# A change to a kernel

A Trainium2 kernel in raw Bass. Each change is traced through the code before it is run; then its result is given, and at the end why.

## The inputs

From the reference program:

~~~python
D_MODEL = 1024
BATCH = 1
SEQ = 256
DEPTH = 2
MIX_WIDTH = D_MODEL
HEAD_DIM = 64
ATTN_WIDTH = D_MODEL // 2
N_Q_HEADS = ATTN_WIDTH // HEAD_DIM
N_KV_HEADS = N_Q_HEADS // 4
KV_WIDTH = N_KV_HEADS * HEAD_DIM
WINDOW = 128
BLOCK = 128
ROPE_THETA = 500000.0
ROPE_DIM = HEAD_DIM // 4
CONV_WIDTH = D_MODEL // 4
CONV_K = 3
POOL_WIDTH = D_MODEL // 4
POOL_WINDOWS = (2, 4, 8, 16)
POOL_GROUP = POOL_WIDTH // len(POOL_WINDOWS)
IN_WIDTH = ATTN_WIDTH + 2 * KV_WIDTH + 3 * CONV_WIDTH + POOL_WIDTH
IN_SPLITS = (ATTN_WIDTH,
             ATTN_WIDTH + KV_WIDTH,
             ATTN_WIDTH + 2 * KV_WIDTH,
             ATTN_WIDTH + 2 * KV_WIDTH + CONV_WIDTH,
             ATTN_WIDTH + 2 * KV_WIDTH + 2 * CONV_WIDTH,
             ATTN_WIDTH + 2 * KV_WIDTH + 3 * CONV_WIDTH)
PEER_HEADS = 8
PEER_NKEYS = 128
PEER_EXPERTS = PEER_NKEYS * PEER_NKEYS
PEER_QDIM = 256
PEER_TOPK = 16
PEER_CHUNK = 128
EPS = 1e-6
MASK_VALUE = -1e30
DEPTH_2 = 1
MIX_WIDTH_2 = D_MODEL
def setup_inputs(seed=0):
    out = dict(first_inputs(seed))
    for name, value in second_inputs(seed + 1).items():
        if name != "x":
            out[name + "_2"] = value
    return out
def setup_inputs(seed=0):
    import zlib
    import numpy as np
    out = dict(_drawn_inputs(seed))
    spreads = {}
    factors = {'norm1_g': 3.465,
     'norm2_g': 3.67,
     'q_norm_g': 8.0,
     'k_norm_g': 8.0,
     'attn_sink': 8.0,
     'mix_norm_w_2': 2.824,
     's5_lambda_re_2': 64.0,
     's5_lambda_im_2': 37.752,
     's5_log_dt_2': 38.032,
     's5_b_re_2': 52.384,
     's5_b_im_2': 52.056,
     's5_c_re_2': 54.224,
     's5_c_im_2': 52.008,
     'ssd_conv_b_2': 6.32,
     'ssd_d_2': 168.807,
     'ssd_norm_w_2': 4.289,
     'xa_norm_w_2': 8.0,
     'mem_norm_w_2': 8.0,
     'ffn_norm_w_2': 4.759,
     'ffn_conv_b_2': 33.946,
     'final_norm_w_2': 21.977}
    for name, (base, spread) in spreads.items():
        noise = np.random.default_rng([zlib.crc32(name.encode()), seed]).standard_normal(out[name].shape)
        drawn = base * np.exp(spread * noise) if base else spread * noise
        out[name] = __import__('jax').numpy.asarray(drawn.astype(out[name].dtype))
    for name, factor in factors.items():
        out[name] = (out[name] * factor).astype(out[name].dtype)
    return out
~~~

## The kernel

This version passes the check below. Parts that the changes do not touch are left out, as marked.

~~~python
import math
from contextlib import ExitStack
import concourse.bass as bass
from concourse import mybir
ALU = mybir.AluOpType
ACT = mybir.ActivationFunctionType
F32 = mybir.dt.float32
F32R = mybir.dt.float32r
I32 = mybir.dt.int32
U32 = mybir.dt.uint32
AX_X = mybir.AxisListType.X
P = 128
T = 256
TT = T // P
D = 1024
KD = D // P
DEPTH = 2
EPS = 1e-6
NEG = -1e30
SLOTS = 8
HIGHS = 4
U_PARAMS, N_PARAMS = 0, 2
U_ADA, N_ADA = 2, 16
U_IN, N_IN = 18, 14
U_ADB, N_ADB = 32, 32
U_OUT, N_OUT = 64, 8
U_WQ, N_WQ = 72, 16
U_EXP, N_EXP = 88, 256
PER_LAYER = U_EXP + N_EXP
# ... lines 30 to 39 left out
L_N1, L_N2, L_BADA, L_QG, L_KG, L_CONV, L_PSC, L_SINK = 0, 8, 16, 64, 65, 66, 72, 74
L_COLS = 90
# ... lines 42 to 47 left out
W_CW, W_CB, W_SN, W_SD, W_UD = _cols(56), _cols(14), _cols(6), _cols(6), _cols(2)
W_FW, W_FB = _cols(66), _cols(22)
W_LR, W_LI, W_DT = _cols(8), _cols(8), _cols(8)
W_DTB, W_ALOG = _cols(12), _cols(12)
W_COLS = _at
_at = 0
C_ID, C_ONE, C_BLK, C_ROT, C_TRI, C_CAUS = (_cols(128) for _ in range(6))
# ... lines 55 to 60 stand in the diff
    if i < 2 * AHEAD:
        return i if i < 2 else 2 * i - 2 - i % 2
    if i < 4 * AHEAD - 2:
        return 4 * ((i - 2 * AHEAD) // 2) + 4 + i % 2
    return i
def layer_stream(layer):
    first = layer * PER_LAYER
    parts = [("params", U_PARAMS, N_PARAMS), ("ada", U_ADA, N_ADA), ("in", U_IN, N_IN),
             ("adb", U_ADB, N_ADB - HOISTED), ("out", U_OUT, N_OUT), ("wq", U_WQ, N_WQ)]
# ... lines 70 to 77 stand in the diff
def hoisted_units(layer):
    own = [(layer * PER_LAYER + U_ADB + i, 16 + i) for i in range(N_ADB - HOISTED, N_ADB)]
    after = (layer + 1) * PER_LAYER
    rest = [(after + U_ADA + i, i) for i in range(N_ADA)] + [(after + U_ADB + i, 16 + i) for i in range(N_ADB - HOISTED)]
    return own + rest if layer + 1 < DEPTH else own
PLACES = [layer_stream(layer) for layer in range(DEPTH)]
STREAM = [u for units, _ in PLACES for u in units] + list(range(BASE2, UNITS))
STARTS = [sum(len(units) for units, _ in PLACES[:n]) for n in range(DEPTH + 1)]
# ... lines 86 to 88 left out
    def mark(self, ins, name):
        self.n[name] = self.n.get(name, 0) + 1
        ins.then_inc(self.sems(name), 1)
# ... lines 92 to 94 left out
    def wait(self, name, value):
        self.eng.wait_ge(self.sems(name), value)
def program(nc, wstream, consts, mixconst, crow, xT, memT, pos, vec2, s5b, s5c, wglu, wdt, out):
    ctx = ExitStack()
    with ctx:
        def sb(name, shape, dt=F32):
            return ctx.enter_context(nc.sbuf_tensor(name, shape, dt))
        def two(name, shape):
            at = -(-nc.sbuf_base // 32) * 32
# ... lines 104 to 107 left out
        def rounded(at, *shape):
            return nc.alloc_sbuf_tensor_at(f"part_at_{at}", [P, *shape], F32R, offset=arena_at + 4 * at)[:, :, :]
        RING, RING_LO = two("ring", [P, SLOTS, D])
        H, H_LO = two("normed", [P, KD, T])
        WK, WK_LO = two("work", [P, 2, D])
        HOT = nc.alloc_sbuf_tensor_at("one_hots", [P, HIGHS, D], F32, offset=-(-nc.sbuf_base // 32) * 32)
        RING_HI = sb("ring_hi", [P, HIGHS, D], F32R)
        H32 = WK[:, :, :].rearrange("p a (k t) -> p (a k) t", t=T)
        STAGE = HOT[:, HIGHS - 1, :].rearrange("p (s c) -> p s c", s=2)
        H_HI = sb("normed_hi", [P, KD, T], F32R)
        X = sb("residual", [P, KD, T])
        CST = sb("consts_sb", [P, C_COLS])
        LV = sb("layer_vectors", [P, L_COLS])
        PK = sb("pool_and_keys", [P, 512])
        MOD = sb("modulation", [P, 48])
# ... lines 123 to 128 stand in the diff
        CROW_KEPT = nc.dram_tensor("c_row_kept", (P, D), F32, kind="Internal").ap()
        RAW = [PK[:, 0:512], RS[:, 0:2, :].rearrange("p a t -> p (a t)"), J[:, 0:2, :].rearrange("p a t -> p (a t)")]
        loaded = [ctx.enter_context(nc.semaphore(f"loaded{i}")) for i in range(SLOTS)]
        units_used = ctx.enter_context(nc.semaphore("units_used"))
        pool_of = [ctx.enter_context(nc.semaphore(f"stage{i}")) for i in range(120)]
        named = {}
        def S(name):
            if name not in named:
                named[name] = pool_of[len(named)]
            return named[name]
# ... lines 139 to 144 left out
        def col(t, c):
            return t[:, c:c + 1]
        ident = CST[:, C_ID:C_ID + P]
        ones = CST[:, C_ONE:C_ONE + P]
        blk64 = CST[:, C_BLK:C_BLK + P]
        rot = CST[:, C_ROT:C_ROT + P]
# ... lines 151 to 155 left out
        class Arena:
# ... lines 157 to 172 left out
            def split(self, *shape):
# ... lines 174 to 177 left out
        def stream(sp, base, u0, u1):
            for n in range(base + u0, base + u1):
                sp.wait_ge(units_used, n - (SLOTS - 1))
                sp.dma_start(RING[:, n % SLOTS, :], wstream[STREAM[n]]).then_inc(loaded[n % SLOTS], 16)
        def arrived(eng, base, u):
            eng.wait_ge(loaded[u % SLOTS], base * (16 // SLOTS) + 16 * (u // SLOTS + 1))
        def used(base, u):
            return base + (u + 1)
        class Tiles:
            def __init__(self):
                self.n = 0
            def bank(self, pe):
                return self.bank_after(pe, "bank_emptied")
            def bank_after(self, pe, emptied):
                if self.n >= 4:
                    pe.wait_ge(S(emptied), self.n - 3)
                self.n += 1
                return 2 + (self.n - 1) % 4
            def linear(self, pe, base, u0, n, hi, lo, s0):
                for i in range(n):
                    b = self.bank(pe)
                    pe.wait_ge(S("split"), s0 + i + 1)
                    unit_product(pe, PS[:, b, 0:T], u0 + i, hi, lo).then_inc(units_used, 1)
        def parts_of(u):
            return RING_HI[:, u % HIGHS, :], RING_LO[:, u % SLOTS, :]
        def unit_product(pe, dst, u, hi, lo):
            w_hi, w_lo = parts_of(u)
            for k in range(KD):
                o = slice(k * P, (k + 1) * P)
                pe.matmul(dst, w_hi[:, o], hi[:, k, :], start=(k == 0), stop=False)
                pe.matmul(dst, w_hi[:, o], lo[:, k, :], start=False, stop=False)
                mm = pe.matmul(dst, w_lo[:, o], hi[:, k, :], start=False, stop=(k == KD - 1))
            return mm
# ... lines 211 to 219 left out
        def split_high(act, base, u, fresh):
            arrived(act.eng, base, u)
            if not fresh:
                act.eng.wait_ge(units_used, base + (u - HIGHS + 1))
# ... lines 224 to 228 left out
        def operand_high(act, hi, full, n, ready, name):
            for k in range(n):
                act.wait(ready, k + 1)
# ... lines 232 to 236 left out
        class Drain:
            def __init__(self, eng):
                self.eng, self.n = eng, 0
            def __call__(self):
                self.n += 1
                return 2 + (self.n - 1) % 4
        def norm_squares(act, src, sq, name):
            act(nc.scalar.activation(sq, src, ACT.Square), name + "_squares")
        def norm_sum(pe, sq, n, name, bank=1):
# ... lines 246 to 249 left out
        def norm_inverse(v, width, name, bank=1):
# ... lines 251 to 284 left out
        with nc.Block() as block:
            @block.sync
            def _(sp):
                sp.dma_start(CST[:, :], consts).then_inc(S("inputs"), 16)
                sp.dma_start(X[:, :, :], xT).then_inc(S("inputs"), 16)
                sp.dma_start(posi, pos).then_inc(S("inputs"), 16)
                for u in range(SLOTS):
                    sp.dma_start(RING[:, u, :], wstream[STREAM[u]]).then_inc(loaded[u], 16)
# ... lines 293 to 298 stand in the diff
                reduce_angle(v, red, ang, tmp)
                quarter_turn(v, red2, red, tmp)
            @block.scalar
            def _(sc):
                act = Steps(sc, S)
                act.wait("angle", 10)
                act(sc.activation(COSSIN[:, 0, :], red2, ACT.Sin), "tables")
                act(sc.activation(COSSIN[:, 1, :], red, ACT.Sin), "tables")
        end_of_block()
        at = {}
        for layer in range(DEPTH):
            base = STARTS[layer]
            place = PLACES[layer][1]
            S_ADA, S_IN, S_ADB, S_OUT, S_WQ, S_EXP = (place[n] for n in ("ada", "in", "adb", "out", "wq", "exp"))
            S_END = S_EXP + N_EXP
            a = Arena()
            CROW = a(D)
            MASK = a(512)
# ... lines 317 to 323 stand in the diff
            VP = a(2, 2, P)
            CU = a(2, T + 2)
            CY = a(2, T)
# ... lines 327 to 343 stand in the diff
                def _(pool):
                    pool.memset(VP, 0.0).then_inc(S("cleared"), 1)
                    pool.memset(CU, 0.0).then_inc(S("cleared"), 1)
                    pool.memset(PU, 0.0).then_inc(S("cleared"), 1)
                @block.tensor
                def _(pe):
# ... lines 350 to 408 stand in the diff
                    arrived(sc, base, 0)
                    sc.activation(LV[:, :], RING[:, 0, 0:L_COLS], ACT.Copy).then_inc(units_used, 1)
                    arrived(sc, base, 1)
                    sc.activation(PK[:, :], RING[:, 1, 0:512], ACT.Copy).then_inc(units_used, 1)
                    norm_squares(act, X[:, :, :], SQ, "n1")
                    norm_root(act, "n1")
                    if layer == 0:
                        act.wait("c_row", 16)
                        act(sc.activation(CROW, CROW, ACT.Silu), "c_act")
# ... lines 418 to 447 stand in the diff
                def _(dve):
                    v = Steps(dve, S)
                    dve.wait_ge(units_used, base + N_PARAMS)
# ... lines 451 to 469 stand in the diff
                    for i in range(HIGHS):
# ... lines 471 to 517 stand in the diff
                        v(dve.tensor_scalar(CY[:, i, :], CU[:, i, 0:T], w[0], None, ALU.mult), "conv")
# ... lines 519 to 525 stand in the diff
                        hi = T + 16 - lo
                        v(dve.tensor_tensor(dst[:, :, lo:hi], src[:, :, lo - m:hi - m], src[:, :, lo + n:hi + n],
                                            ALU.add), "pool")
                    for g, src in enumerate((P2, P4, P8, P16)):
# ... lines 530 to 575 stand in the diff
            Q = a(16, T)
            KS = a(32, P)
            V16 = a(32, 16)
            I16 = a(32, 16, dt=U32)
# ... lines 580 to 594 left out
            with nc.Block() as block:
                @block.sync
                def _(sp):
                    stream(sp, base, S_WQ + SLOTS, S_EXP)
                    def spill(p):
                        sp.wait_ge(S("ahead_gelu"), p + 1)
                        sp.dma_start(SPILL[layer, p], STAGE[:, p % 2, :]).then_inc(S(f"spilled{p % 2}"), 16)
# ... lines 602 to 606 left out
                    for q in range(2):
                        sp.wait_ge(S(f"spilled{q}"), 16 * (AHEAD // 2))
                @block.tensor
                def _(pe):
# ... lines 611 to 613 left out
                    def keys(h):
# ... lines 615 to 617 left out
                        for m in range(4):
                            tt, half = m // 2, m % 2
# ... lines 620 to 622 left out
                    for h in range(8):
                        for i in (2 * h, 2 * h + 1):
                            b = tiles.bank_after(pe, "q_copied")
                            pe.wait_ge(S("split"), i + 1)
                            unit_product(pe, PS[:, b, 0:T], S_WQ + i, H_HI, H_LO).then_inc(units_used, 1)
# ... lines 628 to 631 left out
                    def ahead():
                        for p in range(AHEAD):
                            if p >= 2:
                                pe.wait_ge(S("ahead_gelu"), p - 1)
                            for e in range(2):
                                u = S_EXP + 2 * p + e
                                arrived(pe, base, u)
                                for k in range(KD):
# ... lines 640 to 642 left out
                                    if k == KD - 1:
                                        mm.then_inc(units_used, 1)
                                    yield
                    first = ahead()
# ... lines 647 to 667 left out
                def _(sc):
# ... lines 669 to 674 left out
                    nxt = Drain(sc)
# ... lines 676 to 679 left out
                    for i in range(N_WQ):
                        sc.wait_ge(units_used, used(base, S_WQ + i))
# ... lines 682 to 688 left out
                    def ahead_gelu(p):
                        sc.wait_ge(units_used, used(base, S_EXP + 2 * p + 1))
# ... lines 691 to 792 left out
            with nc.Block() as block:
# ... lines 794 to 799 left out
                def _(sp):
                    def reload(p):
                        if p >= 3:
                            sp.wait_ge(S("weighted"), p - 2)
# ... lines 804 to 894 left out
                def _(dve):
                    def low(i, r):
                        dve.wait_ge(S("high"), r * SLOTS + (i + 1 - V0))
                        dve.tensor_tensor(RING_LO[:, i % SLOTS, :], RING[:, i % SLOTS, :],
                                          RING_HI[:, i % HIGHS, :].bitcast(F32), ALU.subtract).then_inc(S("split"), 1)
# ... lines 900 to 966 left out
        base = STARTS[DEPTH]
# ... lines 968 to 977 left out
        there, a.at = a.at, here
        SYQ = a(6, T)
        mix_at = a.at
        MIX = a(8, T)
        a.at = max(a.at, there)
# ... lines 983 to 988 left out
        there, a.at = a.at, here
        SQ = a(KD, T)
        a.at = there
# ... lines 992 to 1005 left out
        MIX_LO = rounded(mix_at, 8, T)
        with nc.Block() as block:
# ... lines 1008 to 1079 left out
                pe.wait_ge(S("bank_emptied"), tiles.n)
# ... lines 1081 to 1105 left out
            def _(sc):
# ... lines 1107 to 1121 left out
                nxt = Drain(sc)
# ... lines 1123 to 1144 left out
                for i in range(14):
                    act.wait("convolved", i + 1)
                    act.mark(sc.activation(XC[:, i, :], XC[:, i, :], ACT.Silu,
                                           bias=V2[:, W_CB + i:W_CB + i + 1]), "xbc")
# ... lines 1149 to 1165 left out
            def _(dve):
# ... lines 1167 to 1242 left out
                nxt = Drain(dve)
# ... lines 1244 to 1275 left out
                v(dve.tensor_copy(LAST, PS[:, b, 24:48].rearrange("p (a b) -> p a b", a=2)), "bank_emptied")
# ... lines 1277 to 1301 left out
                    v(dve.tensor_copy(CB[:, g, :], PS[:, nxt(), 0:384]), "bank_emptied")
# ... lines 1303 to 1341 left out
                v.mark(dve.tensor_copy(MIX_HI2[:, 2:8, :], MIX[:, 2:8, :]), "mix_low")
# ... lines 1343 to 1357 left out
                    v.mark(dve.tensor_tensor(X[:, i, :], PS[:, nxt(), 0:T], X[:, i, :], ALU.add), "bank_emptied")
# ... lines 1359 to 1361 left out
        a.at = keep
        MEM = a(8, T)
        MN, MN_LO, MN_HI = a.split(8, T)
        SQ, SQ2 = a(8, T), a(8, T)
# ... lines 1366 to 1369 left out
        MX, NMX, SUM = a(8), a(8), a(8)
        PTX = a(4, 2, T)
        with nc.Block() as block:
# ... lines 1373 to 1425 left out
            def _(sc):
# ... lines 1427 to 1436 left out
                nxt = Drain(sc)
# ... lines 1438 to 1448 left out
                for h in range(4):
                    act.wait("maxed", h + 1)
                    for qt in range(TT):
                        i = 2 * h + qt
                        act.mark(sc.activation(EX[:, i, :], PS[:, h % 2, qt * T:(qt + 1) * T], ACT.Exp,
                                               bias=NMX[:, i:i + 1], scale=1.0 / 16, accum_out=SUM[:, i:i + 1]), "exps")
# ... lines 1455 to 1460 left out
            def _(dve):
# ... lines 1462 to 1483 left out
                nxt = Drain(dve)
# ... lines 1485 to 1488 left out
                    v(dve.tensor_copy(PTX[:, h, :, :].rearrange("p a b -> p (a b)"), PS[:, nxt(), :]), "bank_emptied")
                for c in range(8):
                    v.wait("attended", c + 1)
                    v(dve.tensor_copy(OX[:, c, :], PS[:, nxt(), 0:T]), "bank_emptied")
# ... lines 1493 to 1497 left out
                    v.mark(dve.tensor_tensor(X[:, i, :], PS[:, nxt(), 0:T], X[:, i, :], ALU.add), "bank_emptied")
# ... lines 1499 to 1501 left out
        a.at = keep
        SQ = a(KD, T)
# ... lines 1504 to 1506 left out
        with nc.Block() as block:
# ... lines 1508 to 1543 left out
            def _(sc):
# ... lines 1545 to 1551 left out
                for f in range(N_FF):
# ... lines 1553 to 1557 left out
                    act(sc.activation(CV[:, f % 2, :], CV[:, f % 2, :], ACT.Silu,
                                      bias=V2[:, W_FB + f:W_FB + f + 1]), "silu")
# ... lines 1560 to 1622 left out
    for qt in range(TT):
# ... lines 1624 to 1634 left out
def kernel(**inputs):
# ... lines 1636 to 1647 left out
    for l in range(DEPTH):
# ... lines 1649 to 1653 left out
        pv[:, L_QG] = np.tile(g["q_norm_g"][l], 2)
# ... lines 1655 to 1664 left out
        ada = g["w_ada"][l].T.reshape(N_ADA + N_ADB, P, D)
# ... lines 1666 to 1699 left out
    for at, name in ((W_MIX, "mix_norm_w_2"), (W_XA, "xa_norm_w_2"), (W_MEM, "mem_norm_w_2"),
                     (W_FFN, "ffn_norm_w_2"), (W_SN, "ssd_norm_w_2"), (W_CB, "ssd_conv_b_2"),
                     (W_UD, "s5_d_2"), (W_FB, "ffn_conv_b_2")):
# ... lines 1703 to 1739 left out
~~~

## The check

Each version is built for the chip and then run in the instruction-level simulator with its race detector on. The run must end, and the outputs must be finite and agree with the reference within bounds. A version can fail by a data race, a semaphore race, a deadlock, NaN or inf, wrong values, a read of memory that it has not written, or a refusal by the build. The simulator fills memory that was never written with NaN and refuses most reads of bytes that still belong to an earlier tile.

## Change 1, to the kernel above

~~~diff
--- before.py
+++ after.py
@@ -55,6 +55,7 @@
 C_IOTA, C_I16, C_INV = _cols(128), _cols(16), _cols(1)
 C_COLS = _at
 C_MASK, C_CNT = 0, 512
+IN_ORDER = (4, 0, 1, 2, 3) + tuple(range(5, N_IN))
 HOISTED = 8
 HOIST_AT = 14
 def expert_unit(i):
@@ -70,8 +71,9 @@
     units, place = [], {}
     for name, u, n in parts:
         place[name] = len(units)
-        if layer == 0 or name not in ("ada", "adb"):
-            units += range(first + u, first + u + n)
+        order = IN_ORDER if name == "in" else range(n)
+        if name != "adb" and (layer == 0 or name != "ada"):
+            units += [first + u + i for i in order]
     place["exp"] = len(units)
     units += [first + U_EXP + expert_unit(i) for i in range(N_EXP)]
     return units, place
@@ -123,6 +125,7 @@
         S1G = sb("scale_gain", [P, 16])
         RS = sb("rstd", [P, 3, T])
         COSSIN = sb("rope", [P, 2, T])
+        EPS_COL = sb("eps", [P, 1])[:, :]
         J = sb("routes", [P, 3, T])
         PS = ctx.enter_context(nc.psum_tensor("banks", [P, 8, 512], F32))
         SPILL = nc.dram_tensor("spill", (DEPTH, AHEAD, P, 512), F32, kind="Internal").ap()
@@ -293,6 +296,7 @@
             @block.vector
             def _(dve):
                 v = Steps(dve, S)
+                v.mark(dve.memset(EPS_COL, EPS), "eps")
                 v.wait("inputs", 48)
                 v(dve.tensor_copy(posf, posi), "pos")
                 v(dve.tensor_scalar(ang, posf, invf, None, ALU.mult), "pos")
@@ -317,7 +321,8 @@
             INV_CNT = a(2, T)
             Z = a(14, T)
             SQ = a(KD, T)
-            QSQ, QVAR, QN, QR, QT = (a(5, T) for _ in range(5))
+            QSQ, QSTD, QN, QR = (a(5, T) for _ in range(4))
+            QT = a(2, T)
             SC = a(16, T)
             MX, NMX, ESK, SUM = a(16), a(16), a(16), a(16)
             PT = a(8, 2, T)
@@ -327,17 +332,36 @@
             PU, P2, P4, P8, P16 = (a(2, T + 16) for _ in range(5))
             PL = a(2, T)
             MIX, MIX_LO, MIX_HI = a.split(8, T)
+            late = a(D)
+            ADB = [SQ[:, 0:4, :].rearrange("p a b -> p (a b)"), SQ[:, 4:8, :].rearrange("p a b -> p (a b)"), late]
+            N_LATE = N_ADB - HOISTED if layer == 0 else 0
             with nc.Block() as block:
                 @block.sync
                 def _(sp):
                     if layer == 0:
                         sp.dma_start(CROW, crow).then_inc(S("c_row"), 16)
                     sp.dma_start(AR[:, D:2 * D], mixconst).then_inc(S("mix_consts"), 16)
+                    def late_unit(k):
+                        if k < N_LATE:
+                            if k >= 3:
+                                sp.wait_ge(S("modulated"), k - 2)
+                            sp.dma_start(ADB[k % 3], wstream[layer * PER_LAYER + U_ADB + k])\
+                                .then_inc(S(f"late{k % 3}"), 16)
                     if layer == 0:
                         stream(sp, base, SLOTS, S_IN)
                         sp.wait_ge(S("c_act"), 1)
                         sp.dma_start(CROW_KEPT, CROW).then_inc(S("c_row_kept"), 16)
-                    stream(sp, base, max(SLOTS, S_IN if layer == 0 else 0), S_WQ + SLOTS)
+                    stream(sp, base, max(SLOTS, S_IN if layer == 0 else 0), S_OUT + 4)
+                    sp.wait_ge(S("n1_sum"), 1)
+                    for k in range(3):
+                        late_unit(k)
+                    stream(sp, base, S_OUT + 4, S_OUT + 8)
+                    for k in range(3, 8):
+                        late_unit(k)
+                    for i in range(N_OUT):
+                        stream(sp, base, S_WQ + i, S_WQ + i + 1)
+                        late_unit(8 + 2 * i)
+                        late_unit(9 + 2 * i)
                     if layer == 0:
                         sp.wait_ge(S("c_row_kept"), 16)
                 @block.gpsimd
@@ -350,59 +374,104 @@
                     pe.wait_ge(units_used, base + N_PARAMS)
                     norm_sum(pe, SQ, KD, "n1")
                     pe.wait_ge(S("h_low"), KD)
-                    tiles = Tiles()
-                    tiles.linear(pe, base, S_IN, N_IN, H_HI, H_LO, 0)
-                    pe.wait_ge(S("qk_squares"), 1)
-                    for i in range(5):
-                        b = tiles.bank(pe)
-                        pe.matmul(PS[:, b, 0:T], blk64, QSQ[:, i, :], start=True, stop=True)\
+                    def unit(i):
+                        if i >= 4:
+                            pe.wait_ge(S("z_copied"), i - 3)
+                        pe.wait_ge(S("split"), i + 1)
+                        unit_product(pe, PS[:, 2 + i % 4, 0:T], S_IN + i, H_HI, H_LO).then_inc(units_used, 1)
+                    def qk_sum(i):
+                        pe.wait_ge(S("qk_squares"), i + 1)
+                        if i >= 2:
+                            pe.wait_ge(S("qk_std"), i - 1)
+                        pe.matmul(PS[:, 6 - 6 * (i % 2), 0:T], blk64, QSQ[:, i, :], start=True, stop=True)\
                             .then_inc(S("qk_sums"), 1)
-                    pe.wait_ge(S("qk_normed"), 2)
-                    for i in range(5):
-                        b = tiles.bank(pe)
-                        pe.matmul(PS[:, b, 0:T], rot, QN[:, i, :], start=True, stop=True)\
+                    def rotate(i):
+                        pe.wait_ge(S("qk_normed"), i + 1)
+                        if i == 1:
+                            pe.wait_ge(S("qk_std"), 5)
+                        if i >= 2:
+                            pe.wait_ge(S("rot_taken"), i - 1)
+                        pe.matmul(PS[:, 7 - i % 2, 0:T], rot, QN[:, i, :], start=True, stop=True)\
                             .then_inc(S("qk_rotated"), 1)
-                    b = tiles.bank(pe)
-                    for kt in range(TT):
-                        mm = pe.transpose(PS[:, b, kt * P:(kt + 1) * P], Z[:, 5, kt * P:(kt + 1) * P], ident)
-                    mm.then_inc(S("v_turned"), 1)
-                    pe.wait_ge(S("qk_roped"), 1)
-                    for hh in range(8):
+                    def turn_values():
+                        pe.wait_ge(S("z_copied"), 6)
+                        for kt in range(TT):
+                            mm = pe.transpose(PS[:, 1, kt * P:(kt + 1) * P], Z[:, 5, kt * P:(kt + 1) * P], ident)
+                        mm.then_inc(S("v_turned"), 1)
+                    def score(hh):
                         j, half = hh // 2, hh % 2
                         rows = slice(64 * half, 64 * half + 64)
-                        b = tiles.bank(pe)
+                        pe.wait_ge(S("qk_roped"), j + 2)
+                        if hh == 0:
+                            pe.wait_ge(S("qk_std"), 5)
+                        if hh == 1:
+                            pe.wait_ge(S("v_padded"), 2)
+                        if hh >= 2:
+                            pe.wait_ge(S("score_taken"), hh - 1)
                         for qt in range(TT):
-                            mm = pe.matmul(PS[:, b, qt * T:(qt + 1) * T], QR[rows, j, qt * P:(qt + 1) * P],
-                                           QR[rows, 4, :], start=True, stop=True)
+                            mm = pe.matmul(PS[:, hh % 2, qt * T:(qt + 1) * T], QR[rows, j + 1, qt * P:(qt + 1) * P],
+                                           QR[rows, 0, :], start=True, stop=True)
                         mm.then_inc(S("scored"), 1)
-                    pe.wait_ge(S("pooled"), 1)
-                    for i in range(2):
-                        b = tiles.bank(pe)
-                        pe.matmul(PS[:, b, 0:T], PK[:, i * P:(i + 1) * P], PL[:, i, :], start=True, stop=True)\
-                            .then_inc(S("pool_mixed"), 1)
-                    at["pool"] = tiles.n
-                    pe.wait_ge(S("probs"), 1)
-                    for hh in range(8):
-                        b = tiles.bank(pe)
+                    unit(0)
+                    for i in range(5):
+                        unit(i + 1)
+                        qk_sum(i)
+                    unit(6)
+                    turn_values()
+                    rotate(0)
+                    for i in range(1, 5):
+                        unit(6 + i)
+                        rotate(i)
+                    for i in range(3):
+                        unit(11 + i)
+                        score(2 * i)
+                        score(2 * i + 1)
+                    score(6)
+                    score(7)
+                    def turn_probs(hh):
+                        pe.wait_ge(S("probs"), hh // 4 + 1)
+                        if hh < 4:
+                            pe.wait_ge(S("z_copied"), N_IN)
+                        else:
+                            pe.wait_ge(S("probs_taken"), hh - 3)
                         for kt in range(TT):
                             for qt in range(TT):
-                                mm = pe.transpose(PS[:, b, kt * T + qt * P:kt * T + (qt + 1) * P],
+                                mm = pe.transpose(PS[:, 2 + hh % 4, kt * T + qt * P:kt * T + (qt + 1) * P],
                                                   SC[:, 2 * hh + qt, kt * P:(kt + 1) * P], ident)
                         mm.then_inc(S("probs_turned"), 1)
-                    at["attended"] = tiles.n
-                    pe.wait_ge(S("v_padded"), 1)
-                    pe.wait_ge(S("bank_emptied"), tiles.n)
-                    for j in range(4):
-                        b = tiles.bank(pe)
+                    def attend(j):
+                        pe.wait_ge(S("probs_taken"), 2 * j + 2)
+                        if j < 2:
+                            pe.wait_ge(S("score_taken"), 8)
+                        else:
+                            pe.wait_ge(S("mix_low"), j - 1)
                         for n in range(4):
                             half, kt = n // 2, n % 2
-                            mm = pe.matmul(PS[:, b, 0:T], VP[:, kt, half, :], PT[:, 2 * j + half, kt, :],
+                            mm = pe.matmul(PS[:, j % 2, 0:T], VP[:, kt, half, :], PT[:, 2 * j + half, kt, :],
                                            start=(n == 0), stop=(n == 3))
                         mm.then_inc(S("attended"), 1)
-                    pe.wait_ge(S("conv_mixed"), 2)
-                    pe.wait_ge(S("bank_emptied"), tiles.n)
-                    pe.wait_ge(S("mix_low"), 5)
-                    tiles.linear(pe, base, S_OUT, N_OUT, MIX_HI, MIX_LO, N_IN)
+                    for hh in range(4):
+                        turn_probs(hh)
+                    pe.wait_ge(S("pooled"), 1)
+                    pe.wait_ge(S("qk_std"), 5)
+                    pe.wait_ge(S("rot_taken"), 5)
+                    for i in range(2):
+                        pe.matmul(PS[:, 6 + i, 0:T], PK[:, i * P:(i + 1) * P], PL[:, i, :], start=True, stop=True)\
+                            .then_inc(S("pool_mixed"), 1)
+                    attend(0)
+                    attend(1)
+                    for hh in range(4, 8):
+                        turn_probs(hh)
+                    attend(2)
+                    attend(3)
+                    pe.wait_ge(S("mix_low"), 8)
+                    for i in range(N_OUT):
+                        if i < 4:
+                            pe.wait_ge(S("probs_taken"), 5 + i)
+                        else:
+                            pe.wait_ge(S("x_mixed"), i - 3)
+                        pe.wait_ge(S("split"), N_IN + i + 1)
+                        unit_product(pe, PS[:, 2 + i % 4, 0:T], S_OUT + i, MIX_HI, MIX_LO).then_inc(units_used, 1)
                 @block.scalar
                 def _(sc):
                     act = Steps(sc, S)
@@ -418,30 +487,56 @@
                     for i in range(HIGHS):
                         split_high(act, base, S_IN + i, True)
                     operand_high(act, H_HI, H, KD, "n1_applied", "h_high")
-                    nxt = Drain(sc)
+                    def standard(i):
+                        act.wait("qk_sums", i + 1)
+                        act.mark(sc.activation(QSTD[:, i, :], PS[:, 6 - 6 * (i % 2), 0:T], ACT.Sqrt,
+                                               bias=EPS_COL, scale=1.0 / 64), "qk_std")
                     for i in range(N_IN):
                         sc.wait_ge(units_used, used(base, S_IN + i))
-                        b = nxt()
-                        act.mark(sc.activation(Z[:, i, :], PS[:, b, 0:T], ACT.Copy), "bank_emptied")
+                        if i < 5:
+                            act.mark(sc.activation(QSQ[:, i, :], PS[:, 2 + i % 4, 0:T], ACT.Square), "qk_squares")
+                        act.mark(sc.activation(Z[:, i, :], PS[:, 2 + i % 4, 0:T], ACT.Copy), "z_copied")
                         if i + HIGHS < N_IN:
                             split_high(act, base, S_IN + i + HIGHS, False)
-                    act.wait("bank_emptied", N_IN)
-                    act(sc.activation(QSQ, Z[:, 0:5, :], ACT.Square), "qk_squares")
-                    act.wait("qk_inverse", 1)
-                    act(sc.activation(QVAR, QVAR, ACT.Sqrt), "qk_rstd")
-                    act.wait("maxes", 2)
-                    act(sc.activation(ESK, ESK, ACT.Exp), "sink_exp")
-                    for i in range(16):
-                        act.mark(sc.activation(SC[:, i, :], SC[:, i, :], ACT.Exp, bias=NMX[:, i:i + 1],
-                                               accum_out=SUM[:, i:i + 1]), "exps")
+                        if 2 <= i < 7:
+                            standard(i - 2)
+                        if i == 7:
+                            act.wait("v_turned", 1)
+                            act.wait("cleared", 3)
+                            vt = PS[:, 1, 0:T].rearrange("p (k h d) -> p k h d", k=2, h=2)
+                            act.mark(sc.activation(VP[:, :, 0, 0:64], vt[:, :, 0, :], ACT.Copy), "v_padded")
+                            act.mark(sc.activation(VP[:, :, 1, 64:128], vt[:, :, 1, :], ACT.Copy), "v_padded")
+                    def exponentials(g):
+                        act.wait("maxes", 2 * g + 2)
+                        act.mark(sc.activation(ESK[:, 8 * g:8 * g + 8], ESK[:, 8 * g:8 * g + 8], ACT.Exp), "sink_exp")
+                        for i in range(8 * g, 8 * g + 8):
+                            act.mark(sc.activation(SC[:, i, :], SC[:, i, :], ACT.Exp, bias=NMX[:, i:i + 1],
+                                                   accum_out=SUM[:, i:i + 1]), "exps")
+                    exponentials(0)
+                    exponentials(1)
                     for i in range(HIGHS):
                         split_high(act, base, S_OUT + i, False)
+                    def probs_copy(hh):
+                        act.wait("probs_turned", hh + 1)
+                        act.mark(sc.activation(PT[:, hh, :, :].rearrange("p a b -> p (a b)"), PS[:, 2 + hh % 4, :],
+                                               ACT.Copy), "probs_taken")
+                    def attended_high(j):
+                        act.wait("attended", j + 1)
+                        act.mark(sc.activation(MIX_HI[:, j, :], PS[:, j % 2, 0:T], ACT.Copy), "mix_high")
+                    for hh in range(4):
+                        probs_copy(hh)
                     act.wait("conv_mixed", 2)
-                    act.wait("bank_emptied", at["pool"])
-                    act.mark(sc.activation(MIX_HI[:, 4:8, :], MIX[:, 4:8, :], ACT.Copy), "mix_high")
-                    for j in range(4):
-                        act.wait("bank_emptied", at["attended"] + j + 1)
-                        act.mark(sc.activation(MIX_HI[:, j, :], MIX[:, j, :], ACT.Copy), "mix_high")
+                    act.mark(sc.activation(MIX_HI[:, 4:6, :], MIX[:, 4:6, :], ACT.Copy), "side_high")
+                    for i in range(2):
+                        act.wait("pool_mixed", i + 1)
+                        act.mark(sc.activation(MIX_HI[:, 6 + i, :], PS[:, 6 + i, 0:T], ACT.Copy,
+                                               scale=LV[:, L_PSC + i:L_PSC + i + 1]), "side_high")
+                    attended_high(0)
+                    attended_high(1)
+                    for hh in range(4, 8):
+                        probs_copy(hh)
+                    attended_high(2)
+                    attended_high(3)
                     for i in range(HIGHS, N_OUT):
                         split_high(act, base, S_OUT + i, False)
                 @block.vector
@@ -451,19 +546,18 @@
                     norm_inverse(v, D, "n1")
                     if layer == 0:
                         v.wait("c_act", 1)
-                    def modulation(u0, n, c):
-                        for i in range(n if layer == 0 else 0):
-                            u = u0 + i
+                        for i in range(N_ADA):
+                            u = S_ADA + i
                             arrived(dve, base, u)
                             dve.tensor_tensor_reduce(RING[:, u % SLOTS, :], RING[:, u % SLOTS, :], CROW, 1.0, 0.0,
-                                                     ALU.mult, ALU.add, MOD[:, c + i:c + i + 1])\
-                                .then_inc(units_used, 1)
-                    modulation(S_ADA, N_ADA, 0)
-                    ready = 16
-                    if layer == 0:
+                                                     ALU.mult, ALU.add, MOD[:, i:i + 1]).then_inc(units_used, 1)
                         dve.wait_ge(units_used, used(base, S_ADA + N_ADA - 1))
-                    else:
-                        ready = 40
+                    def modulation(k0, k1):
+                        for k in range(k0, min(k1, N_LATE)):
+                            dve.wait_ge(S(f"late{k % 3}"), 16 * (k // 3 + 1))
+                            v.mark(dve.tensor_tensor_reduce(ADB[k % 3], ADB[k % 3], CROW, 1.0, 0.0, ALU.mult, ALU.add,
+                                                            MOD[:, 16 + k:17 + k]), "modulated")
+                    ready = 16 if layer == 0 else 40
                     v(dve.tensor_tensor(MOD[:, 0:ready], MOD[:, 0:ready], LV[:, L_BADA:L_BADA + ready], ALU.add), "mod")
                     v(dve.tensor_scalar(S1G[:, 0:8], MOD[:, 8:16], 1.0, None, ALU.add), "mod")
                     v(dve.tensor_tensor(S1G[:, 0:8], S1G[:, 0:8], LV[:, L_N1:L_N1 + 8], ALU.mult), "mod")
@@ -471,47 +565,67 @@
                         split_low(v, S_IN + i, i)
                     norm_apply(v, H[:, :, :], X[:, :, :], S1G[:, 0:8], MOD[:, 0:8], "n1")
                     operand_low(v, H_LO, H, H_HI, KD, "h_high", "h_low")
-                    for i in range(HIGHS, N_IN):
+                    def low(i):
                         split_low(v, S_IN + i, i)
-                    dve.wait_ge(units_used, used(base, S_IN + N_IN - 1))
-                    modulation(S_ADB, 3, 16)
-                    nxt = Drain(dve)
-                    nxt.n = N_IN
-                    v.n["bank_emptied"] = N_IN
-                    for i in range(5):
-                        v.wait("qk_sums", i + 1)
-                        v(dve.tensor_scalar(QVAR[:, i, :], PS[:, nxt(), 0:T], 1.0 / 64, EPS, ALU.mult, ALU.add),
-                          "bank_emptied")
-                    v(dve.reciprocal(QVAR, QVAR), "qk_inverse")
-                    modulation(S_ADB + 3, 2, 19)
-                    v.wait("qk_rstd", 1)
-                    v(dve.scalar_tensor_tensor(QN[:, 0:4, :], Z[:, 0:4, :], LV[:, L_QG:L_QG + 1], QVAR[:, 0:4, :],
-                                               ALU.mult, ALU.mult), "qk_normed")
-                    v(dve.scalar_tensor_tensor(QN[:, 4, :], Z[:, 4, :], LV[:, L_KG:L_KG + 1], QVAR[:, 4, :],
-                                               ALU.mult, ALU.mult), "qk_normed")
-                    v(dve.tensor_tensor(QR, QN, COSSIN[:, 0:1, :].to_broadcast([P, 5, T]), ALU.mult), "qk_cos")
-                    modulation(S_ADB + 5, 1, 21)
-                    for i in range(5):
+                    def qk_norm(i):
+                        gain = L_KG if i == 0 else L_QG
+                        v.wait("qk_std", i + 1)
+                        v(dve.reciprocal(QSTD[:, i, :], QSTD[:, i, :]), "qk_inverse")
+                        v(dve.scalar_tensor_tensor(QN[:, i, :], Z[:, i, :], LV[:, gain:gain + 1], QSTD[:, i, :],
+                                                   ALU.mult, ALU.mult), "qk_normed")
+                        v.mark(dve.tensor_tensor(QR[:, i, :], QN[:, i, :], COSSIN[:, 0, :], ALU.mult), "qk_cos")
+                    def qk_rope(i):
                         v.wait("qk_rotated", i + 1)
-                        v(dve.tensor_tensor(QT[:, i, :], PS[:, nxt(), 0:T], COSSIN[:, 1, :], ALU.mult),
-                          "bank_emptied")
-                    v(dve.tensor_tensor(QR, QR, QT, ALU.add), "qk_roped")
-                    v.wait("v_turned", 1)
-                    v.wait("cleared", 3)
-                    b = nxt()
-                    vt = PS[:, b, 0:T].rearrange("p (k h d) -> p k h d", k=2, h=2)
-                    v(dve.tensor_copy(VP[:, :, 0, 0:64], vt[:, :, 0, :]), "v_padded")
-                    v(dve.tensor_copy(VP[:, :, 1, 64:128], vt[:, :, 1, :]), "bank_emptied")
-                    v.wait("mix_consts", 16)
-                    modulation(S_ADB + 6, 2, 22)
-                    for hh in range(8):
+                        v(dve.tensor_tensor(QT[:, i % 2, :], PS[:, 7 - i % 2, 0:T], COSSIN[:, 1, :],
+                                            ALU.mult), "rot_taken")
+                        v.wait("qk_cos", i + 1)
+                        v.mark(dve.tensor_tensor(QR[:, i, :], QR[:, i, :], QT[:, i % 2, :], ALU.add), "qk_roped")
+                    def take_score(hh):
                         v.wait("scored", hh + 1)
                         v(dve.scalar_tensor_tensor(SC[:, 2 * hh:2 * hh + 2, :].rearrange("p a b -> p (a b)"),
-                                                   PS[:, nxt(), :], 0.125, MASK, ALU.mult, ALU.add), "bank_emptied")
-                    v(dve.tensor_reduce(MX, SC, AX_X, ALU.max), "max")
-                    v(dve.tensor_tensor(MX, MX, LV[:, L_SINK:L_SINK + 16], ALU.max), "max")
-                    v(dve.tensor_scalar(NMX, MX, -1.0, None, ALU.mult), "maxes")
-                    v(dve.tensor_tensor(ESK, LV[:, L_SINK:L_SINK + 16], MX, ALU.subtract), "maxes")
+                                                   PS[:, hh % 2, :], 0.125, MASK, ALU.mult, ALU.add), "score_taken")
+                        v.mark(dve.tensor_reduce(MX[:, 2 * hh:2 * hh + 2], SC[:, 2 * hh:2 * hh + 2, :], AX_X, ALU.max),
+                               "max")
+                    def maxes(g):
+                        o, s = slice(8 * g, 8 * g + 8), slice(L_SINK + 8 * g, L_SINK + 8 * g + 8)
+                        v.wait("max", 5 * g + 4)
+                        v(dve.tensor_tensor(MX[:, o], MX[:, o], LV[:, s], ALU.max), "max")
+                        v.mark(dve.tensor_scalar(NMX[:, o], MX[:, o], -1.0, None, ALU.mult), "maxes")
+                        v.mark(dve.tensor_tensor(ESK[:, o], LV[:, s], MX[:, o], ALU.subtract), "maxes")
+                    def probabilities(g):
+                        o = slice(8 * g, 8 * g + 8)
+                        v.wait("exps", 8 * g + 8)
+                        v.wait("sink_exp", g + 1)
+                        v(dve.tensor_tensor(SUM[:, o], SUM[:, o], ESK[:, o], ALU.add), "soft")
+                        v(dve.reciprocal(SUM[:, o], SUM[:, o]), "soft")
+                        v.mark(dve.tensor_tensor(SC[:, o, :], SC[:, o, :], SUM[:, o].unsqueeze(2).to_broadcast([P, 8, T]),
+                                                 ALU.mult), "probs")
+                    low(4)
+                    low(5)
+                    low(6)
+                    qk_norm(0)
+                    low(7)
+                    qk_norm(1)
+                    low(8)
+                    qk_norm(2)
+                    low(9)
+                    low(10)
+                    qk_norm(3)
+                    low(11)
+                    qk_rope(0)
+                    low(12)
+                    qk_norm(4)
+                    qk_rope(1)
+                    low(13)
+                    qk_rope(2)
+                    qk_rope(3)
+                    qk_rope(4)
+                    v.wait("mix_consts", 16)
+                    for hh in range(4):
+                        take_score(hh)
+                    maxes(0)
+                    v.wait("cleared", 3)
+                    v.wait("z_copied", 12)
                     v(dve.tensor_tensor(CU[:, :, 1:T + 1], Z[:, 10:12, :], Z[:, 6:8, :], ALU.mult), "conv")
                     for i in range(2):
                         w = [LV[:, L_CONV + 2 * n + i:L_CONV + 2 * n + i + 1] for n in range(3)]
@@ -519,7 +633,12 @@
                         for n in (1, 2):
                             v(dve.scalar_tensor_tensor(CY[:, i, :], CU[:, i, n:n + T], w[n], CY[:, i, :],
                                                        ALU.mult, ALU.add), "conv")
-                        v(dve.tensor_tensor(MIX[:, 4 + i, :], CY[:, i, :], Z[:, 8 + i, :], ALU.mult), "conv_mixed")
+                        v.mark(dve.tensor_tensor(MIX[:, 4 + i, :], CY[:, i, :], Z[:, 8 + i, :], ALU.mult), "conv_mixed")
+                    for hh in range(4, 8):
+                        take_score(hh)
+                    maxes(1)
+                    probabilities(0)
+                    v.wait("z_copied", 14)
                     v(dve.tensor_copy(PU[:, :, 8:8 + T], Z[:, 12:14, :]), "pool")
                     for dst, src, lo, m, n in ((P2, PU, 1, 1, 0), (P4, P2, 2, 1, 1), (P8, P4, 4, 2, 2),
                                                (P16, P8, 8, 4, 4)):
@@ -530,46 +649,39 @@
                         r = slice(64 * (g % 2), 64 * (g % 2) + 64)
                         v(dve.tensor_tensor(PL[r, g // 2, :], src[r, g // 2, 8:8 + T], INV_CNT[r, g // 2, :],
                                             ALU.mult), "pool")
-                    v(dve.tensor_tensor(PL, PL, Z[:, 12:14, :], ALU.subtract), "pooled")
-                    for i in range(2):
-                        v.wait("pool_mixed", i + 1)
-                        v(dve.tensor_scalar(MIX[:, 6 + i, :], PS[:, nxt(), 0:T], LV[:, L_PSC + i:L_PSC + i + 1],
-                                            None, ALU.mult), "bank_emptied")
-                    modulation(S_ADB + 8, 16, 24)
-                    v.wait("exps", 16)
-                    v.wait("sink_exp", 1)
-                    v(dve.tensor_tensor(SUM, SUM, ESK, ALU.add), "soft")
-                    v(dve.reciprocal(SUM, SUM), "soft")
-                    v(dve.tensor_tensor(SC, SC, SUM.unsqueeze(2).to_broadcast([P, 16, T]), ALU.mult), "probs")
-                    for hh in range(8):
-                        v.wait("probs_turned", hh + 1)
-                        v(dve.tensor_copy(PT[:, hh, :, :].rearrange("p a b -> p (a b)"), PS[:, nxt(), :]),
-                          "bank_emptied")
-                    if layer == 0:
-                        dve.wait_ge(units_used, used(base, S_ADB + N_ADB - HOISTED - 1))
-                        v(dve.tensor_tensor(MOD[:, 16:40], MOD[:, 16:40], LV[:, L_BADA + 16:L_BADA + 40], ALU.add),
-                          "mod")
-                    v(dve.tensor_scalar(S1G[:, 8:16], MOD[:, 32:40], 1.0, None, ALU.add), "mod")
-                    v(dve.tensor_tensor(S1G[:, 8:16], S1G[:, 8:16], LV[:, L_N2:L_N2 + 8], ALU.mult), "mod")
+                    v.mark(dve.tensor_tensor(PL, PL, Z[:, 12:14, :], ALU.subtract), "pooled")
+                    probabilities(1)
                     for i in range(HIGHS):
                         split_low(v, S_OUT + i, N_IN + i)
+                    modulation(0, 8)
+                    v.wait("side_high", 1)
+                    v.mark(dve.tensor_tensor(MIX_LO[:, 4:6, :], MIX[:, 4:6, :], MIX_HI[:, 4:6, :].bitcast(F32),
+                                             ALU.subtract), "side_low")
+                    for i in range(2):
+                        v.wait("side_high", i + 2)
+                        v.mark(dve.scalar_tensor_tensor(MIX_LO[:, 6 + i, :], PS[:, 6 + i, 0:T],
+                                                        LV[:, L_PSC + i:L_PSC + i + 1], MIX_HI[:, 6 + i, :].bitcast(F32),
+                                                        ALU.mult, ALU.subtract), "side_low")
                     for j in range(4):
-                        v.wait("attended", j + 1)
-                        v(dve.tensor_copy(MIX[:, j, :], PS[:, nxt(), 0:T]), "bank_emptied")
-                    v.wait("mix_high", 1)
-                    v.mark(dve.tensor_tensor(MIX_LO[:, 4:8, :], MIX[:, 4:8, :], MIX_HI[:, 4:8, :].bitcast(F32),
-                                             ALU.subtract), "mix_low")
-                    for j in range(4):
-                        v.wait("mix_high", j + 2)
-                        v.mark(dve.tensor_tensor(MIX_LO[:, j, :], MIX[:, j, :], MIX_HI[:, j, :].bitcast(F32),
+                        v.wait("mix_high", j + 1)
+                        v.mark(dve.tensor_tensor(MIX_LO[:, j, :], PS[:, j % 2, 0:T], MIX_HI[:, j, :].bitcast(F32),
                                                  ALU.subtract), "mix_low")
+                    if layer == 0:
+                        v.wait("modulated", 8)
+                        v(dve.tensor_tensor(MOD[:, 16:24], MOD[:, 16:24], LV[:, L_BADA + 16:L_BADA + 24], ALU.add), "mod")
                     for i in range(N_OUT):
                         if i + HIGHS < N_OUT:
                             split_low(v, S_OUT + i + HIGHS, N_IN + i + HIGHS)
                         dve.wait_ge(units_used, used(base, S_OUT + i))
-                        v.mark(dve.scalar_tensor_tensor(X[:, i, :], PS[:, nxt(), 0:T], col(MOD[:, 16:24], i),
-                                                        X[:, i, :], ALU.mult, ALU.add), "bank_emptied")
-                    v.wait("bank_emptied", nxt.n)
+                        v.mark(dve.scalar_tensor_tensor(X[:, i, :], PS[:, 2 + i % 4, 0:T], col(MOD[:, 16:24], i),
+                                                        X[:, i, :], ALU.mult, ALU.add), "x_mixed")
+                        modulation(8 + 2 * i, 10 + 2 * i)
+                    if layer == 0:
+                        v.wait("modulated", N_LATE)
+                        v(dve.tensor_tensor(MOD[:, 24:40], MOD[:, 24:40], LV[:, L_BADA + 24:L_BADA + 40], ALU.add), "mod")
+                    v(dve.tensor_scalar(S1G[:, 8:16], MOD[:, 32:40], 1.0, None, ALU.add), "mod")
+                    v(dve.tensor_tensor(S1G[:, 8:16], S1G[:, 8:16], LV[:, L_N2:L_N2 + 8], ALU.mult), "mod")
+                    v.wait("x_mixed", N_OUT)
             end_of_block()
             a = Arena()
             SQ = a(KD, T)
~~~

### Trace

**Step 1. The hunks, in order.**
- `IN_ORDER` puts weight unit 4 (keys) first in the "in" part; "adb" leaves the unit stream for both layers.
- `EPS_COL` is a new [P, 1] SBUF column, written by a Vector memset in the first block.
- Arena: `QVAR` becomes `QSTD`, `QT` shrinks to two tiles, and `late = a(D)` is added; `ADB` aliases `SQ` twice plus `late`.
- Sync: `late_unit(k)` loads modulation weights on `late0..2`, interleaved with the stream.
- PE: `Tiles` is replaced by fixed banks: 2–5 for projections and transposes, 6/0 for `qk_sum`, 7/6 for `rotate`, 1 for the value transpose, 0/1 for scores and attention, 6/7 for the pool.
- Scalar: takes Z, squares, the square root, VP, PT and `MIX_HI`; names `z_copied`, `qk_std`, `probs_taken`, `side_high`, `mix_high`.
- Vector: per-tile norm, rope, scores, two softmax halves, then `side_low`, `mix_low`, `x_mixed`, `modulated`.

**Step 2. Does the ring arithmetic survive the shorter stream?** `arrived` needs `base` to be a multiple of 8. Layer 0 now has 2+16+14+8+16+256 = 312 = 39·8 units, and layer 1 has 2+14+8+16+256 = 296 = 37·8. For layer 0, S_IN=18, S_OUT=32, S_WQ=40 and S_EXP=56. The slots agree.

**Step 3. Are keys and queries still paired after the reorder?** Z[0] is the key tile and Z[1..4] are the queries. `gain = L_KG if i == 0 else L_QG` matches. `score` reads `QR[rows, j + 1, ...]` against `QR[rows, 0, :]` after `qk_roped >= j + 2`. For j=0 that is 2, which covers tiles 0 and 1; for j=3 it is 5. Values remain tile 5.

**Step 4. Space.** The arena grows by 1024 − 768 = 256 floats, 1 KiB, and `eps` adds a small column. The arena's size is in left-out lines, so the total cannot be formed.

**Step 5. Projection banks.** `unit(4)` writes bank 2 after `z_copied >= 1`; `unit(13)` writes bank 3 after `z_copied >= 10`, so tile 9 has been copied. Scalar reads each bank for the square before its Z copy, so the later count covers both reads, because that queue is strict FIFO. The same FIFO covers Vector's read of Z[i], which waits for `qk_std >= i+1`, marked two trips after that copy.

**Step 6. Can the interleaving of `qk_sum` and `standard` lock?** `qk_sum(2)` needs `qk_squares >= 3` and `qk_std >= 1`. Scalar marks the latter in trip 2, needing only unit 2 and `qk_sum(0)`, both already issued by PE. `qk_sum(4)` needs `qk_std >= 3`, from trip 4, which needs unit 4 and `qk_sum(2)`. On Vector, `qk_norm(0)` comes after `low(6)`, whose high part is made in Scalar trip 2. `low(11)` needs Scalar trip 7, hence unit 7, which needs split 8; `low(7)` has supplied it. `low(13)` needs unit 9, behind `rotate(2)`, which needs `qk_normed` 3 and `rot_taken` 1, both earlier on Vector. No cycle lies here.

**Step 7. Banks 0, 1, 6, 7.** `qk_sum` puts tiles 0, 2, 4 in bank 6 and 1, 3 in bank 0. `rotate(1)` takes bank 6 after `qk_std >= 5`; `score(0)` takes bank 0 after the same count. `score(1)` takes bank 1 after `v_padded >= 2`. The pool products need `qk_std` 5 and `rot_taken` 5. Vector reads pool bank 6+i only after `side_high >= i+2`, behind Scalar's read. Attention tile 2 reuses bank 0 after `mix_low >= 1`, which follows both readers. All are ordered, by bank as the Trainium skill's PSUM page asks.

**Step 8. Late modulation loads.** k=0..2 wait for `n1_sum`, protecting `SQ`; the increment is in `norm_sum`, left out. For k=3 the wait is `modulated >= 1`, so slot 0 was consumed and one load at a time uses `late0`. Vector waits 16, 32, ... on each name. The DMA page's warning about two transfers sharing a semaphore is respected. Sync has sent units through 39 before it can stall on k=3, so the OUT units 0–3 needed before `modulation(0, 8)` are present. Later, unit 40+i waits for OUT unit i, then loads 8+2i and 9+2i, the pair that Vector takes after its trip i. The last pair is 22 and 23, giving `N_LATE` = 24. This pacing terminates provided the OUT units run.

**Step 9. Operand rules.** Scalar writes VP, PT and `MIX_HI` from PSUM into SBUF. Vector's new `scalar_tensor_tensor` for `MIX_LO[:, 6 + i, :]` has one PSUM tensor, one SBUF tensor and a pointer scalar, within the one-PSUM-tensor limit. GpSimd touches no PSUM. `EPS_COL` is written in the first block, before its first use as a bias in a later one.

**Step 10. Does every part of the mixed operand announce itself under the name PE waits for?** Before the output projection PE has:
`pe.wait_ge(S("mix_low"), 8)`.
The increments on Vector, listed one by one, are:
- `MIX_LO[:, 4:6, :]` marks `"side_low"`, once.
- `MIX_LO[:, 6 + i, :]` marks `"side_low"`, twice.
- `MIX_LO[:, j, :]` for j = 0..3 marks `"mix_low"`, four times.

`mark` does `ins.then_inc(self.sems(name), 1)`, so each adds one. The total for `mix_low` is 4, against a wait for 8.

**Step 11. Could another source supply the missing four?** The removed code made one mark for tiles 4:8 and four for j, and waited for 5, so the earlier total was exact and no carried-over value was included. In the new block no Scalar, GpSimd or Sync line marks `mix_low`; Scalar uses `mix_high` and `side_high`. The other printed `mix_low` mark is in the later mixer block, which cannot run until this one ends. Counting `side_low` too would give only 7, and the names are distinct semaphores through `pool_of[len(named)]`.

**Step 12. What stalls behind it?** In layer 0, PE passes `attend(3)` since `mix_low >= 2` is reached, then stops. OUT unit 0 is never multiplied, so `units_used` stays at 32. Vector finishes the j loop with `mix_low` at 4, splits OUT unit 4 if its data and high part arrive, and needs `units_used >= 33`. Scalar's `split_high(S_OUT + 4)` needs 33 also. Sync stops at `stream(S_WQ, ...)`, which needs 33. Only the blocked PE can raise it, so no schedule escapes.

**Step 13. Weighing.** The orderings traced before this point hold on the printed lines. The unseen arena size leaves a small chance of a refusal by the build. The `mix_low` count is certain on every schedule and is reached in layer 0's first block, before any output exists. The forecast is a hang of PE on `mix_low`, with Vector, Scalar and Sync waiting on `units_used`.

Verdict before the run: it deadlocks (chance of passing: 2 in 100).

### Result

The version deadlocked.

~~~text
DeadlockException: Deadlock detected!
simulate(): machine quiescent with 18 timeline(s) still parked — deadlock:
  core 0 I-1169: parked on SemWait { wait: SyncWait { sync_type: semaphore, id: 108, ant_name: Some("units_used"), wait_mode: sem_ge_imm, wait_value: Some(33), wait_reg: None }, receive_overhead_ns: 8 }
  core 0 I-1475: parked on SemWait { wait: SyncWait { sync_type: semaphore, id: 144, ant_name: Some("stage35"), wait_mode: sem_ge_imm, wait_value: Some(19), wait_reg: None }, receive_overhead_ns: 7 }
  core 0 I-1552: parked on SemWait { wait: SyncWait { sync_type: semaphore, id: 96, ant_name: Some("barrier_Pool_Activation_PE_DVE_SP_gather"), wait_mode: sem_ge_imm, wait_value: Some(4), wait_reg: None }, receive_overhead_ns: 8 }
[cut]
~~~

## Trying a fix

Steps 10 to 12 found it: PE waits for `mix_low` 8 and only four arrive. The printed `units_used` 33 needs the blocked OUT unit 0; `stage35` at 19 is likely Vector's wait for OUT unit 4's high part. PE must wait for `mix_low` 4 and `side_low` 3.

~~~diff
--- before.py
+++ after.py
@@ -465,5 +465,6 @@
                     attend(2)
                     attend(3)
-                    pe.wait_ge(S("mix_low"), 8)
+                    pe.wait_ge(S("mix_low"), 4)
+                    pe.wait_ge(S("side_low"), 3)
                     for i in range(N_OUT):
                         if i < 4:
~~~

Vector marks `mix_low` four times and `side_low` three times before it needs any OUT unit, so both waits end, and together they cover all eight tiles of `MIX_LO`. Each mark follows the matching high copy, which covers `MIX_HI`. The counts for `attend` stay intact because the names are not merged. No space is added. The remaining risk is a race or wrong value after this point, hidden by the early stop; the printed counts show none. Chance of passing: 82 in 100.

The patched version passed the check.

The patched version passed in the simulator, so the counts 4 and 3 can be reached and no second fault showed behind the early stop; it was not run on a chip. The patch cures the fault and gives up no part of the change: PE needs all eight tiles of `MIX_LO` before the output projection in any case. The reading of `stage35` rested on left-out lines and stays a likelihood. PE's own wait on `mix_low` is not among the printed parked lines; the recount and the pass of a patch that changes only these waits bear it out. The words "before it needs any OUT unit" hold only for the products: Vector splits OUT units 0 to 3 before these marks, and that needs their weights and high parts, but no OUT product.

## Why change 1 failed

The rule comes from the code: a wait for at least a count is released only if the increments under that very name can reach it. Before the change all low parts shared one name: one mark for `MIX_LO[:, 4:8, :]` and four for the j loop met the wait for 5 exactly. The change moved the side tiles to `side_low` and raised the wait on `mix_low`. A chip would be harmed too: the Trainium skill's page on debugging hangs lists unsatisfiable semaphore waits as a cause of hangs (not run).

The trace in hindsight. The forecast was right, and step 10 decided it; step 11 excluded other sources. Step 12 is loose and step 13 false on Vector: "with Vector, Scalar and Sync waiting on `units_used`". Vector must first split OUT unit 4, whose high part Scalar cannot make, so it likely parks on a high-part count. Step 1 is false in "for both layers": the removed condition already kept "adb" out of layer 1, so only layer 0 loses it. Step 9 is too broad for `MIX_HI`: its tiles 4 and 5 come from `MIX` in SBUF. None of these slips touches the verdict. Steps 4 and 8 rested on left-out lines for the arena and `n1_sum`. The pass of the patched version settles the space doubt and, for the simulator, the orderings of steps 5 to 9.

To carry over. When one semaphore's marks are split between two names, recount the marks under each name and compare them with every wait on it, and check that the waits together still cover every part of the operand.
